# A change to a kernel

A Trainium2 kernel in raw Bass. Each change is traced through the code before it is run; then its result is given, and at the end why.

## The inputs

From the reference program:

~~~python
D_MODEL = 1024
BATCH = 1
SEQ = 512
DEPTH = 2
GRID_W = 64
CTX_LEN = 256
N_MIXERS = 2
N_ATT = (DEPTH + 1) // 2
N_RWKV = DEPTH // 2
HEAD_DIM = 64
ATT_Q_HEADS = D_MODEL // HEAD_DIM
ATT_KV_HEADS = ATT_Q_HEADS // 4
ATT_GROUP = ATT_Q_HEADS // ATT_KV_HEADS
WINDOW = 128
BLOCK = 128
ROPE_BASE = 10000.0
RWKV_HEADS = D_MODEL // HEAD_DIM
DECAY_LORA = 64
ICLR_LORA = 64
GATE_LORA = 128
D_FF = 4 * D_MODEL
NORM_EPS = 1e-6
GN_EPS = 64e-5
NEG_INF = -1e30
F32 = jnp.float32
PLE_DIM = 256
N_EVEN = (DEPTH + 1) // 2
N_ODD = DEPTH // 2
DA_HEADS = 4
DA_HEAD_DIM = 64
DA_V_DIM = 2 * DA_HEAD_DIM
DA_QK_WIDTH = DA_HEADS * 2 * DA_HEAD_DIM
DA_WIDTH = DA_HEADS * DA_V_DIM
HG_HEADS = 4
HG_KDIM = 128
HG_VDIM = 128
HG_KWIDTH = HG_HEADS * HG_KDIM
HG_WIDTH = HG_HEADS * HG_VDIM
HG_CHUNK = 64
DL_HEADS = 16
DL_HEAD_DIM = D_MODEL // DL_HEADS
DL_PAIRS = ((128, 1), (512, 4), (2048, 16))
FFN_DIM = 4 * D_MODEL
ROPE_THETA = 500000.0
ROT_DIM = 64 // 4
ALPHA = (2 * DEPTH) ** 0.25
def setup_inputs(seed=0):
    out = dict(first_inputs(seed))
    for name, value in second_inputs(seed + 1).items():
        if name != "x":
            out[name + "_2"] = value
    return out
def setup_inputs(seed=0):
    import zlib
    import numpy as np
    out = dict(_drawn_inputs(seed))
    spreads = {}
    factors = {'ada_b': 2.792,
     'att_q_gain': 8.0,
     'att_k_gain': 8.0,
     'att_sink': 8.0,
     'rwkv_w1': 5.484,
     'rwkv_w2': 5.829,
     'rwkv_gn_g': 3.213,
     'rwkv_gn_b': 46.947,
     'da_lambda_2': 5.601,
     'da_subln_g_2': 64.0,
     'hg_lb_logits_2': 26.859,
     'hg_norm_g_2': 64.0,
     'ple_norm_g_2': 4.297,
     'ln1_g_2': 4.101,
     'ln1_b_2': 4.279,
     'ln2_g_2': 4.182,
     'ln2_b_2': 4.528}
    for name, (base, spread) in spreads.items():
        noise = np.random.default_rng([zlib.crc32(name.encode()), seed]).standard_normal(out[name].shape)
        drawn = base * np.exp(spread * noise) if base else spread * noise
        out[name] = jnp.asarray(drawn.astype(out[name].dtype))
    for name, factor in factors.items():
        out[name] = (out[name] * factor).astype(out[name].dtype)
    return out
~~~

## The kernel

This version passes the check below. Parts that the changes do not touch are left out, as marked.

~~~python
from contextlib import ExitStack
import numpy as np
import concourse.bass as bass
from concourse import mybir
P = 128
F32 = mybir.dt.float32
F32R = mybir.dt.float32r
ALU = mybir.AluOpType
ACT = mybir.ActivationFunctionType
AX = mybir.AxisListType
MUL, ADD, SUB, MAX, MIN = ALU.mult, ALU.add, ALU.subtract, ALU.max, ALU.min
T = 512
TC = 256
TT = T + TC
# ... lines 15 to 23 left out
    at = 0
# ... lines 25 to 35 left out
class Sig:
# ... lines 37 to 39 left out
    def up(self, *key, by=1):
        self.n += by
        assert not self.final or self.value[key] == self.n, (self.name, key)
        self.value[key] = self.n
        return self.sem, by
    def at(self, *key):
        assert not self.final or key in self.value, (self.name, key)
        return self.sem, self.value.get(key, 1)
# ... lines 48 to 51 left out
    def also(self, *key):
        self.value[key] = self.n
# ... lines 54 to 98 left out
    for p, (_, stage, kc) in enumerate(PANELS):
# ... lines 100 to 110 left out
UNITS, PUNITS, FIRST = _units()
def program(nc, ins, out_d, scratch):
    ctx = ExitStack()
    uid = [0]
    def alloc(stack, shape, dt=F32, name="t"):
        uid[0] += 1
        return stack.enter_context(nc.sbuf_tensor(f"{name}{uid[0]}", shape, dt))
    sigs = []
    def sig(name):
        sigs.append(Sig(ctx, nc, name))
        return sigs[-1]
    def after(e, *done):
        for s in done:
            e.wait_ge(*s.all())
    B = [ctx.enter_context(nc.psum_tensor(f"ps{i}", [P, 512], F32)) for i in range(8)]
# ... lines 126 to 129 left out
    SPLIT0 = (alloc(ctx, [P, 8, P], F32R, "whi"), alloc(ctx, [P, 8, P], F32R, "wlo"))
# ... lines 131 to 137 left out
    SPLIT = {}
    def split_buffers(stage, st, n=2):
        SPLIT[stage] = [SPLIT0] + [(alloc(st, [P, 8, P], F32R, "whi"), alloc(st, [P, 8, P], F32R, "wlo"))
                                   for _ in range(n)]
# ... lines 142 to 167 left out
    def act_hi(e, u):
        p, kc, m, _, held, _ = UNITS[u]
        w = RW[p % RING][:, :].rearrange("p (k n) -> p k n", k=kc)[:, :, m * P:m * P + P]
        if m == 0:
            e.wait_ge(*w_in[p % RING].at(p))
        if held is not None:
            e.wait_ge(*unit_done[PANELS[UNITS[held][0]][1]].at("unit", held))
        e.activation(unit(u)[0][:, 0:kc, :], w, ACT.Copy).then_inc(*w_hi.up(u))
    def dve_lo(e, u):
        p, kc, m, _, _, _ = UNITS[u]
        w = RW[p % RING][:, :].rearrange("p (k n) -> p k n", k=kc)[:, :, m * P:m * P + P]
        hi, lo = unit(u)
        e.wait_ge(*w_hi.at(u))
        e.tensor_tensor(lo[:, 0:kc, :], w, hi[:, 0:kc, :].bitcast(F32), SUB).then_inc(*w_lo.up(u))
    def pe_tile(e, u, out, x):
        kc = UNITS[u][1]
        hi, lo = unit(u)
        e.wait_ge(*w_lo.at(u))
        for k in range(kc):
            xh, xl = x(k)
            e.matmul(out, hi[:, k, :], xh, start=k == 0, stop=False)
            e.matmul(out, lo[:, k, :], xh, start=False, stop=False)
            last = e.matmul(out, hi[:, k, :], xl, start=False, stop=k == kc - 1)
        return last
    c_in, v_in, x_in, r_in, cs_in = sig("cst_in"), sig("vec_in"), sig("x_in"), sig("ctx_in"), sig("tables0_in")
    sc_ac, sc_dv = sig("silu_exp"), sig("silu_dve")
    stS = ExitStack()
    SG = alloc(stS, [P, 2, T], name="sg")
    stC = ExitStack()
    CR = alloc(stC, [P, 8, TC], name="ctx")
# ... lines 198 to 208 stand in the diff
        e.dma_start(VEC[:, :], ins["vec"]).then_inc(*v_in.up("vec", by=16))
        e.dma_start(X[:, :, :], ins["xT"].rearrange("p (k t) -> p k t", k=8)).then_inc(*x_in.up("x", by=16))
        e.dma_start(CR[:, :, :], ins["ctxT"].rearrange("p (k t) -> p k t", k=8)).then_inc(*r_in.up("ctx", by=16))
        e.dma_start(CS[:, :, :], ins["cs0"].rearrange("p (a t) -> p a t", a=2)).then_inc(*cs_in.up("cs", by=16))
# ... lines 213 to 230 left out
    ad_mm, ad_tr, ad_ac, ad_dv = sig("ada_row_mm"), sig("ada_tr"), sig("ada_row"), sig("ada_add")
# ... lines 232 to 253 left out
    def ada_row(e, n):
# ... lines 255 to 257 left out
        e.activation(AROW[n % 2][:, :], ada_bank(n)[0:2, 0:256], ACT.Copy).then_inc(*ad_ac.up(n))
# ... lines 259 to 270 left out
            e.wait_ge(*ad_dv.at("one", l, which))
            e.tensor_tensor(m, m, vec(f"n{which + 1}{l}", 0, 8).unsqueeze(2).broadcast_to([P, 8, 2]),
                            MUL).then_inc(*ad_dv.up("mod", l, which))
    class Norm:
# ... lines 275 to 281 stand in the diff
            self.moved = [x for x in order if x[0] > 0]
        def sums(self, s):
            o, n, _ = self.segs[s]
            return self.A[:, o:o + n]
        def tile_act(self, e, i, ready):
# ... lines 287 to 290 left out
            else:
                j = self.moved.index((k, s))
                q = self.Q[j % 4][:, 0:self.segs[s][1]]
                if j > 3:
                    e.wait_ge(*self.dv.at("sum", *self.moved[j - 4]))
            e.activation(q, self.src(k, self.segs[s]), ACT.Square).then_inc(*self.ac.up("sq", k, s))
        def tile_dve(self, e, i, ready):
# ... lines 298 to 301 left out
            e.wait_ge(*self.ac.at("sq", k, s))
            if k > 1:
                e.wait_ge(*self.dv.at("sum", k - 1, s))
            e.tensor_tensor(self.sums(s), self.sums(s), self.Q[j % 4][:, 0:self.segs[s][1]],
                            ADD).then_inc(*self.dv.up("sum", k, s))
        def total(self, e, s):
            e.wait_ge(*self.dv.at("sum", 7, s))
# ... lines 309 to 317 left out
        def act_step(self, e, i):
# ... lines 319 to 324 left out
            if i > 0:
# ... lines 326 to 328 left out
                e.activation(self.hi[:, k, o:o + n], self.Q[(i - 1) % 4][:, 0:n],
                             ACT.Copy).then_inc(*self.ac.up("hi", s, k))
        def dve_step(self, e, i):
            if i < len(self.steps):
                s, k = self.steps[i]
                if k == 0:
                    e.wait_ge(*self.ac.at("r", s))
                if i < 4:
                    e.wait_ge(*self.dv.at("sum", *self.moved[-1]))
                else:
                    e.wait_ge(*self.dv.at("lo", *self.steps[i - 4]))
                n = self.segs[s][1]
                e.tensor_tensor(self.Q[i % 4][:, 0:n], self.src(k, self.segs[s]), self.sums(s),
                                MUL).then_inc(*self.dv.up("mul", s, k))
            if i > 1:
                s, k = self.steps[i - 2]
                o, n, _ = self.segs[s]
                e.wait_ge(*self.ac.at("hi", s, k))
                e.tensor_tensor(self.lo[:, k, o:o + n], self.Q[(i - 2) % 4][:, 0:n], self.hi[:, k, o:o + n].bitcast(F32),
                                SUB).then_inc(*self.dv.up("lo", s, k))
        def parts(self, e, s, x):
            def part(k):
                e.wait_ge(*self.dv.at("lo", s, k))
# ... lines 352 to 366 stand in the diff
    QTILES = [(0, 0), (1, 0), (0, 1), (1, 1)] + [(m, s) for m in range(2, 10) for s in range(2)]
    QNEXT = {0: 2, 3: 3, **{2 * m: m + 2 for m in range(2, 10)}}
    VTILES = [(m, s) for m in range(2) for s in range(2)]
    def qk_dst(t):
        m, s = QTILES[t]
        o, n, _ = BOTH[s]
        return QT[:, m, o:o + n] if m < 8 else KT[:, m - 8, o:o + n]
    def qk_gain(t):
        return vec("qg") if QTILES[t][0] < 8 else vec("kg")
    def hsrc(hi, lo, sg):
        return lambda k: (hi[:, k, sg[0]:sg[0] + sg[1]], lo[:, k, sg[0]:sg[0] + sg[1]])
    def ada0_pe(e):
# ... lines 379 to 382 left out
        n0.total(e, 0)
        n0.total(e, 1)
        ada_tr(e, 7)
    def ada0_act(e):
        for n in range(8):
            if n == 7:
                act_hi(e, QU)
# ... lines 390 to 421 left out
    def qkv_pe(e):
        def norm(t):
            n = BOTH[QTILES[t][1]][1]
            e.wait_ge(*qk_ac.at("sq", t))
            if t > 1:
                e.wait_ge(*qk_ac.at("ln", t - 2))
            e.matmul(B[4 + t % 2][:, 0:n], BONES, SQ[t % 2][:, 0:n], start=True, stop=True).then_inc(*qk_mm.up("norm", t))
        def rope(t):
            if QTILES[t][1] == 1:
                return
            e.wait_ge(*qk_dv.at("gain", t))
            if t > 0:
                e.wait_ge(*qk_dv.at("sin", max(x for x in range(t) if QTILES[x][1] == 0)))
            e.matmul(B[6][:, :], PERM[0], QR[t % 2][:, :], start=True, stop=True).then_inc(*qk_mm.up("rope", t))
        for t, (m, s) in enumerate(QTILES):
# ... lines 437 to 439 left out
            pe_tile(e, QU + m, B[t % 4][:, 0:BOTH[s][1]], x if m else n0.parts(e, s, x)).then_inc(
# ... lines 441 to 456 left out
    def qkv_vtr(e, t):
        e.wait_ge(*qk_ac.at("vcopy", t))
        if t > 0:
            e.wait_ge(*qk_dv.at("v", t - 1))
        else:
            e.wait_ge(*qk_ac.at("ln", 19))
        for b in range(BOTH[VTILES[t][1]][1] // P):
            i = e.transpose(B[4][:, b * P:b * P + P], VTMP[t % 2][:, b * P:b * P + P], ID)
# ... lines 465 to 467 left out
    def qkv_act(e):
        def norm(t):
            n = BOTH[QTILES[t][1]][1]
            r = RR[t % 2][:, 0:n]
            e.wait_ge(*qk_mm.at("norm", t))
            if t > 1:
                e.wait_ge(*qk_dv.at("gain", t - 2))
# ... lines 475 to 477 left out
        for t, (m, s) in enumerate(QTILES):
            n = BOTH[s][1]
            q, sq = QR[t % 2][:, 0:n], SQ[t % 2][:, 0:n]
            if t in QNEXT:
                act_hi(e, QU + QNEXT[t])
# ... lines 483 to 488 stand in the diff
                    e.wait_ge(*qk_mm.at("rope", t - 2))
            e.activation(q, B[t % 4][:, 0:n], ACT.Copy).then_inc(*qk_ac.up("copy", t))
            e.wait_ge(*qk_ac.at("copy", t))
            e.activation(sq, q, ACT.Square).then_inc(*qk_ac.up("sq", t))
        norm(19)
        for t, (m, s) in enumerate(VTILES):
            n = BOTH[s][1]
            e.wait_ge(*qk_mm.at(*(("unit", QU + 10 + m) if s else ("vtile", t))))
# ... lines 497 to 502 stand in the diff
            n = BOTH[s][1]
            q, d = QR[t % 2][:, 0:n], qk_dst(t)
            e.wait_ge(*qk_ac.at("r", t))
            i = e.scalar_tensor_tensor(out=d if s else q, in0=q, scalar=qk_gain(t), in1=RR[t % 2][:, 0:n], op0=MUL, op1=MUL)
            i.then_inc(*qk_dv.up("gain", t))
            if s:
                qk_dv.also("out", t)
        def rope(t):
            if QTILES[t][1] == 1:
                return
            q, sq, d = QR[t % 2][:, :], SQ[t % 2][:, :], qk_dst(t)
            e.wait_ge(*qk_dv.at("gain", t))
            e.tensor_tensor(d, q, CS[:, 0, :], MUL).then_inc(*qk_dv.up("cos", t))
            e.wait_ge(*qk_mm.at("rope", t))
            e.tensor_tensor(sq, B[6][:, :], CS[:, 1, :], MUL).then_inc(*qk_dv.up("sin", t))
            e.wait_ge(*qk_dv.at("sin", t))
            e.tensor_tensor(d, d, sq, ADD).then_inc(*qk_dv.up("out", t))
        e.wait_ge(*cs_in.all())
        for t, (m, s) in enumerate(QTILES):
            if t in QNEXT:
                dve_lo(e, QU + QNEXT[t])
# ... lines 524 to 526 left out
                rope(t - 2)
        gain(19)
        rope(18)
        for t, (m, s) in enumerate(VTILES):
            o, n, _ = BOTH[s]
# ... lines 532 to 549 stand in the diff
    ABASE = [sum(len(x) for x in ATILES[:n]) for n in range(NAU)]
    AWIN = {ABASE[n] + j: ATILES[n][j][2] < 4 for n in range(NAU) for j in range(len(ATILES[n]))}
    TBASE = [sum(len(AUNITS[x][2]) for x in range(n)) for n in range(NAU)]
    def att_score_read(e, t):
        if t >= 0:
            e.wait_ge(*(at_dv if AWIN[t] else at_ac).at("score", t))
# ... lines 556 to 567 stand in the diff
            e.wait_ge(*at_dv.at("prob", n, 3))
            nb = len(blocks)
            for j in range(nb + 2):
                if j < nb:
                    t = TBASE[n] + j
                    if t > 1:
                        e.wait_ge(*at_ac.at("pt", t - 2))
                    for i in range(4):
                        x = e.transpose(B[4 + t % 2][:, i * P:i * P + P], S4[n % 3][:, i, j * P:j * P + P], ID)
                    x.then_inc(*at_mm.up("tr", t))
# ... lines 578 to 587 stand in the diff
        for n in range(NAU + 2):
            if 0 < n < 17:
                ada_tr(e, 7 + n)
            if n < NAU:
                scores(n)
# ... lines 593 to 596 left out
    def att_act(e):
        def scores(n):
            for j, (i, i0, b0, cnt) in enumerate(ATILES[n]):
# ... lines 600 to 602 left out
                e.wait_ge(*at_mm.at("score", t))
                if n > 2:
                    e.wait_ge(*at_mm.at("s4", n - 3))
                e.activation(S4[n % 3][:, i, i0 * P:(i0 + cnt) * P], B[t % 4][:, 0:cnt * P], ACT.Copy,
                             scale=0.125).then_inc(*at_ac.up("score", t))
        def soft(n):
            nb, s, sm = len(AUNITS[n][2]), S4[n % 3], NSM[:, n % 3, :, :]
            e.wait_ge(*at_dv.at("neg", n))
            for i in range(4):
                e.activation(s[:, i, 0:nb * P], s[:, i, 0:nb * P], ACT.Exp, bias=sm[:, i, 1:2],
                             accum_out=sm[:, i, 2:3]).then_inc(*at_ac.up("exp", n, i))
            e.wait_ge(*at_dv.at("es", n))
            e.activation(sm[:, :, 3], sm[:, :, 3], ACT.Exp).then_inc(*at_ac.up("es", n))
        def out(n):
# ... lines 617 to 635 stand in the diff
            nb, s, sm = len(blocks), S4[n % 3], NSM[:, n % 3, :, :]
            for j, (i, i0, b0, cnt) in enumerate(ATILES[n]):
                t = ABASE[n] + j
                if not AWIN[t]:
                    continue
                e.wait_ge(*at_mm.at("score", t))
                if n > 2:
                    e.wait_ge(*at_mm.at("s4", n - 3))
                e.scalar_tensor_tensor(out=s[:, i, i0 * P:(i0 + cnt) * P], in0=B[t % 4][:, 0:cnt * P], scalar=0.125,
                                       in1=WM[:, mask:mask + cnt, :].rearrange("p a b -> p (a b)"), op0=MUL,
                                       op1=ADD).then_inc(*at_dv.up("score", t))
                at_dv.also("scores", n)
            if nw:
                e.wait_ge(*at_dv.at("scores", n))
            e.wait_ge(*at_ac.at("score", ABASE[n] + len(ATILES[n]) - 1))
            e.tensor_reduce(sm[:, :, 0], s[:, :, 0:nb * P], AX.X, MAX).then_inc(*at_dv.up("max", n))
            sk = VCOLS["sink"][0] + 4 * g
            e.wait_ge(*at_dv.at("max", n))
            e.tensor_tensor(sm[:, :, 1], sm[:, :, 0], VEC[:, sk:sk + 4], MAX).then_inc(*at_dv.up("smax", n))
            e.wait_ge(*at_dv.at("smax", n))
            e.tensor_scalar(sm[:, :, 1], sm[:, :, 1], -1.0, None, MUL).then_inc(*at_dv.up("neg", n))
        def soft(n):
            g, nb, s, sm = AUNITS[n][0], len(AUNITS[n][2]), S4[n % 3], NSM[:, n % 3, :, :]
            sk = VCOLS["sink"][0] + 4 * g
            e.wait_ge(*at_dv.at("neg", n))
            e.tensor_tensor(sm[:, :, 3], sm[:, :, 1], VEC[:, sk:sk + 4], ADD).then_inc(*at_dv.up("es", n))
            e.wait_ge(*at_ac.at("es", n))
            e.tensor_tensor(sm[:, :, 2], sm[:, :, 2], sm[:, :, 3], ADD).then_inc(*at_dv.up("den", n))
            e.wait_ge(*at_dv.at("den", n))
            e.reciprocal(sm[:, :, 2], sm[:, :, 2]).then_inc(*at_dv.up("rden", n))
            e.wait_ge(*at_dv.at("rden", n))
            for i in range(4):
                e.tensor_scalar(s[:, i, 0:nb * P], s[:, i, 0:nb * P], sm[:, i, 2:3], None,
# ... lines 669 to 690 stand in the diff
    class Proj:
        def __init__(self, u0, mm, ac, dv, src, segs, add, tail, then, ready=None):
            self.ready = ready
            self.u0, self.mm, self.ac, self.dv, self.src, self.segs, self.add = u0, mm, ac, dv, src, segs, add
# ... lines 695 to 713 left out
        def act(self, e):
            ns = len(self.segs)
            for m in range(9):
                if m < 6:
                    act_hi(e, self.u0 + m + 2)
                if m == 7:
                    for u in self.then:
                        act_hi(e, u)
# ... lines 722 to 724 left out
        def dve(self, e):
            ns = len(self.segs)
            for m in range(8):
                if m < 6:
                    dve_lo(e, self.u0 + m + 2)
                if m == 7:
                    for u in self.then:
                        dve_lo(e, u)
# ... lines 733 to 739 left out
    def gated(layer, part):
        def add(e, m, sg, b):
            d = res(m, sg)
            return e.scalar_tensor_tensor(out=d, in0=b, scalar=ADA[:, layer, part, m, sg[2]:sg[2] + 1], in1=d,
# ... lines 744 to 766 stand in the diff
            self.norm, self.tail, self.then, self.bank_read = norm, tail, then, bank_read
            self.stage, self.src, self.segs, self.gate, self.alpha, self.tick = stage, src, segs, gate, alpha, tick
            self.mm, self.ac, self.dv = sig(stage + "_mm"), sig(stage + "_act"), sig(stage + "_dve")
            unit_done[stage] = self.mm
            n_all = sum(s[1] for s in segs)
            self.HH, self.HL = HH, HL
            self.HD = [(alloc(st, [P, 4, n_all], F32R, "dh"), alloc(st, [P, 4, n_all], F32R, "dl")) for _ in range(2)]
            self.R = [alloc(st, [P, T], name="relu") for _ in range(2)]
            self.u0 = FIRST[stage]
# ... lines 776 to 783 left out
            for x in order:
                self.tiles.append(x + (f,))
# ... lines 786 to 799 left out
        def pe(self, e):
            for t, (kind, q, m, s, u, f) in enumerate(self.tiles):
# ... lines 802 to 809 left out
                else:
                    x = hsrc(*self.HD[q % 2], self.segs[s])
                    if m == 0 and s == 0:
                        e.wait_ge(*self.dv.at("slice", q))
# ... lines 814 to 818 left out
        def act(self, e):
            for t, (kind, q, m, s, u, f) in enumerate(self.tiles):
# ... lines 821 to 827 left out
                    self.tail.tile_act(e, t - 1 - self.end, self.dv.at("add", t - 1))
                if kind == "f":
                    r = self.R[f % 2][:, 0:n]
                    e.wait_ge(*self.mm.at(*self.key(t)))
                    if f > 1:
                        e.wait_ge(*self.dv.at("lo", f - 2))
                    e.activation(r, B[t % 6][:, 0:n], ACT.Relu).then_inc(*self.ac.up("relu", f))
                    e.wait_ge(*self.dv.at("sq", f))
                    if q > 1 and m == 0:
                        e.wait_ge(*self.mm.at("slice", q - 2))
                    e.activation(self.HD[q % 2][0][:, m, o:o + n], r, ACT.Copy).then_inc(*self.ac.up("hi", f))
# ... lines 839 to 841 left out
                self.tail.tile_act(e, t - self.end, self.dv.at("add", t))
        def dve(self, e):
            for t, (kind, q, m, s, u, f) in enumerate(self.tiles):
# ... lines 845 to 852 left out
                    self.tail.tile_dve(e, t - 1 - self.end, self.dv.at("add", t - 1))
                if kind == "f":
# ... lines 855 to 857 left out
                    e.tensor_tensor(r, r, r, MUL).then_inc(*self.dv.up("sq", f))
                    e.wait_ge(*self.ac.at("hi", f))
                    e.tensor_tensor(dl[:, m, o:o + n], r, dh[:, m, o:o + n].bitcast(F32),
                                    SUB).then_inc(*self.dv.up("lo", f))
# ... lines 862 to 875 left out
                self.tail.tile_dve(e, t - self.end, self.dv.at("add", t))
# ... lines 877 to 891 left out
    n1.hi, n1.lo = HH0, HL0
# ... lines 893 to 953 left out
        o, n, _ = sg
        return FE[o // CH:(o + n) // CH, :, idx, m, :].rearrange("c p t -> p c t")
    def ft_key(g, i, s):
        segs, u = MIXES[g][1], FU + MIXES[g][3] + i
# ... lines 958 to 966 left out
    def feat_pe(e):
        after(e, mlp0.dv)
        for s, sg in enumerate(BOTH):
            o, n, c = sg
            for k in range(8):
                e.wait_ge(*fn_ac.at("sq", s, k))
                e.matmul(B[s][:, 0:n], ONES, H[:, k, o:o + n], start=k == 0, stop=k == 7).then_inc(*fn_mm.up(s, k))
        def tile(g, i, s):
# ... lines 975 to 980 left out
            hi, lo = unit(u)
# ... lines 982 to 1046 left out
    def feat_act(e):
        after(e, mlp0.mm, mlp0.dv, ad_dv)
        for s, sg in enumerate(BOTH):
            o, n, c = sg
            for k in range(8):
                e.activation(H[:, k, o:o + n], res(k, sg), ACT.Square).then_inc(*fn_ac.up("sq", s, k))
# ... lines 1053 to 1067 left out
        def mix(g):
            mu, segs, nu, u0 = MIXES[g]
            a, z = segs[0][0], segs[-1][0] + segs[-1][1]
            for k in range(8):
# ... lines 1072 to 1074 left out
                e.activation(XMH[:, k, a:z], MX[k % 2][:, a:z], ACT.Copy).then_inc(*ft_ac.up("mix", g, k))
# ... lines 1076 to 1085 left out
        for s, (o, n, c) in enumerate(BOTH):
            e.wait_ge(*ft_mm.at(*ft_key(1, 0, s)))
            e.activation(LR[1][:, o:o + n], B[ft_bank(1, 0, s)][0:64, 0:n], ACT.Copy).then_inc(*ft_ac.up("evac", 1, 0, s))
        nexthi(1, 0)
        mix(2)
        for i in range(2):
            e.wait_ge(*ft_mm.at(*ft_key(2, i, 0)))
            e.activation(SG[:, i, :], B[ft_bank(2, i, 0)][:, :], ACT.Sigmoid).then_inc(*ft_ac.up("evac", 2, i, 0))
# ... lines 1094 to 1097 left out
        e.activation(A2[:, :], RW[p % RING][0:64, 1024:2048], ACT.Copy).then_inc(*ft_ac.up("a2"))
        for h in range(2):
            e.activation(TM[10 + h], RW[p % RING][:, h * T:h * T + T], ACT.Copy).then_inc(*ft_ac.up("w2", h))
        mix(3)
        e.wait_ge(*ft_dv.at("nb"))
        for i in range(8):
            e.wait_ge(*ft_mm.at(*ft_key(3, i, 0)))
            e.activation(BS[:, i, :], B[ft_bank(3, i, 0)][:, :], ACT.Copy).then_inc(*ft_ac.up("evac", 3, i, 0))
# ... lines 1106 to 1443 left out
    def blocks(t):
        return t.rearrange("d a p n -> (d a p) n")[:, 0:16 * CH].rearrange("p (i t) -> p i t", t=CH)[:, :, 0:16]
    def heads(t, d, par):
# ... lines 1447 to 1449 left out
        for seg, d, i, _ in SEGS:
# ... lines 1451 to 1938 left out
                    e.tensor_tensor(a0[:, :], a0[:, :], a[:, :], ADD).then_inc(*rd_dv.up("sum", n))
                    e.wait_ge(*rd_ac.at("hi", m))
                    e.tensor_tensor(RL[:, m, :], a0[:, :], RH[:, m, :].bitcast(F32), SUB).then_inc(*rd_dv.up("lo", m))
# ... lines 1942 to 2047 left out
    class Ffn:
        def __init__(self, l, dv):
            self.l, self.before, self.tail, self.then = l, dv, None, ()
            st = ExitStack()
# ... lines 2052 to 2054 left out
            Q = [alloc(st, [P, T], name="lq") for _ in range(3)]
            A, M, R = [alloc(st, [P, T], name="l" + x) for x in "amr"]
# ... lines 2057 to 2228 left out
    AAS = [[alloc(stE, [P, CH], name="aa") for _ in range(2)] for _ in range(2)]
# ... lines 2230 to 2256 left out
    DUNITS = [(h, qb) for qb in range(4) for h in range(4)]
# ... lines 2258 to 2272 left out
    def even_pe(e):
# ... lines 2274 to 2292 left out
        def scores(n):
            h, qb = DUNITS[n]
# ... lines 2295 to 2302 left out
        def out(n):
            h, qb = DUNITS[n]
# ... lines 2305 to 2337 left out
        def head(h, s):
            x_ = h % 2
            QP, KP, QO, KS = HW[x_]
            def intra(c):
                A, b = AAS[x_][c // 2 % 2], hbank(h, "a", c)
# ... lines 2343 to 2383 left out
    def even_act(e):
# ... lines 2385 to 2403 left out
        def soft(n):
            S, sm, nk = S2[n % 3], NS2[:, n % 3, :, :], DUNITS[n][1] * P + P
            e.wait_ge(*da_dv.at("neg", n))
            for c in range(2):
                e.activation(S[:, c, 0:nk], S[:, c, 0:nk], ACT.Exp, bias=sm[:, 1, c:c + 1],
                             accum_out=sm[:, 2, c:c + 1]).then_inc(*da_ac.up("exp", n, c))
        def out(n):
            qb = DUNITS[n][1]
# ... lines 2412 to 2497 left out
    def even_dve(e):
# ... lines 2499 to 2527 left out
        def scores(n):
            h, qb = DUNITS[n]
# ... lines 2530 to 2543 left out
        def soft(n):
            S, sm, nk = S2[n % 3], NS2[:, n % 3, :, :], DUNITS[n][1] * P + P
            e.wait_ge(*da_ac.at("exp", n, 1))
            e.reciprocal(sm[:, 2, 0:2], sm[:, 2, 0:2]).then_inc(*da_dv.up("rden", n))
            e.wait_ge(*da_dv.at("rden", n))
            e.tensor_tensor(sm[:, 2, 1:2], sm[:, 2, 1:2], SM[:, 4:5], MUL).then_inc(*da_dv.up("lden", n))
            e.wait_ge(*da_dv.at("lden", n))
            e.tensor_scalar(S[:, 0, 0:nk], S[:, 0, 0:nk], sm[:, 2, 0:1], None, MUL).then_inc(*da_dv.up("p0", n))
            e.wait_ge(*da_dv.at("p0", n))
            e.scalar_tensor_tensor(out=S[:, 0, 0:nk], in0=S[:, 1, 0:nk], scalar=sm[:, 2, 1:2], in1=S[:, 0, 0:nk],
                                   op0=MUL, op1=ADD).then_inc(*da_dv.up("prob", n))
        def out(n):
            h, qb = DUNITS[n]
# ... lines 2557 to 2576 left out
        e.tensor_tensor(L3[:, 1, :], lb2[:, 0, :], L3[:, 0, :], SUB).then_inc(*ev_dv.up("lba"))
        e.tensor_tensor(L3[:, 2, :], lb2[:, 1, :], L3[:, 0, :], SUB).then_inc(*ev_dv.up("lb1"))
# ... lines 2579 to 2587 left out
        for t in range(12, 28):
            dve_lo(e, EU + t + 2)
            m, bk = t % 4, B[t % 4]
            if t < 16 or t >= 24:
                e.wait_ge(*ev_ac.at("sig", t))
# ... lines 2593 to 2608 left out
        def head(h, s):
# ... lines 2610 to 2613 left out
            def intra(c):
                A, bk = AAS[x][c // 2 % 2], hbank(h, "a", c)
# ... lines 2616 to 2621 left out
                e.copy_predicated(A[r0:r0 + hf, 0:CH], MU[r0:r0 + hf, 0:CH], bk[r0:r0 + hf, 0:CH]).then_inc(
# ... lines 2623 to 2625 left out
            if s == 0:
# ... lines 2627 to 2631 left out
                e.tensor_tensor(c3(QP[:, :]), bc, bc[:, :, CH // 2 - 1:CH // 2].broadcast_to([P, 8, CH]),
                                SUB).then_inc(*hg_dv.up("qp", h))
                e.tensor_tensor(c3(KS[:, :]), bc[:, :, CH - 1:CH].broadcast_to([P, 8, CH]), bc,
                                SUB).then_inc(*hg_dv.up("ks", h))
# ... lines 2636 to 2667 left out
        for k in range(8):
            e.wait_ge(*ev_ac.at("hi", k))
            e.tensor_tensor(EXL[:, k, :], EOM[:, k, :], EXH[:, k, :].bitcast(F32), SUB).then_inc(*ev_dv.up("lo", k))
# ... lines 2671 to 2693 left out
    LUNITS = [(g, qb) for g in range(4) for qb in range(4)]
# ... lines 2695 to 2714 left out
    def odd_pe(e):
# ... lines 2716 to 2731 left out
        def scores(n, half):
            g, qb = LUNITS[n]
# ... lines 2734 to 2737 left out
            for i in (2 * half, 2 * half + 1):
                rows = slice(64 * (i % 2), 64 * (i % 2) + 64)
                if 4 * n + i > 1:
                    e.wait_ge(*dl_dv.at("score", (4 * n + i - 2) // 4, (i - 2) % 4))
                e.matmul(B[i % 2][:, 0:nk], Q8[g % 2][rows, i // 2, qb * P:qb * P + P], K8[g % 2][rows, i // 2, 0:nk],
                         start=True, stop=True).then_inc(*dl_mm.up("score", n, i))
        def out(n):
            g, qb = LUNITS[n]
# ... lines 2746 to 2750 left out
            for b in range(qb + 1):
                t = LBASE[n] + b
                if t > 1:
                    e.wait_ge(*dl_ac.at("pt", t - 2))
# ... lines 2755 to 2760 left out
            e.wait_ge(*dl_ac.at("pt", LBASE[n] + qb))
# ... lines 2762 to 2780 left out
    def odd_act(e):
        e.preload_act_table_set(LN_EXP)
        after(e, ffn0.mm, ffn0.dv)
        e.dma_start(OCS[:, :, :], ins["cs1"].rearrange("p (a t) -> p a t", a=2)).then_inc(*od_in.up("cs", by=16))
        e.dma_start(OMK[:, :, :], ins["mk"].rearrange("p (a t) -> p a t", a=4)).then_inc(*od_in.up("mk", by=16))
        act_hi(e, OU + 1)
        def tile(t):
# ... lines 2788 to 2793 left out
            e.activation(dst[:, :], B[5 + t % 2][:, :], ACT.Copy).then_inc(*od_ac.up("tile", t))
            act_hi(e, OU + t + 2)
        def soft(n):
            S, sm, nk = D4[n % 3], DNS[:, n % 3, :, :], LUNITS[n][1] * P + P
            e.wait_ge(*dl_dv.at("neg", n))
            for c in range(4):
                e.activation(S[:, c, 0:nk], S[:, c, 0:nk], ACT.Exp, bias=sm[:, 1, c:c + 1],
                             accum_out=sm[:, 2, c:c + 1]).then_inc(*dl_ac.up("exp", n, c))
        def out(n):
            g, qb = LUNITS[n]
            for b in range(qb + 1):
# ... lines 2805 to 2808 left out
                e.activation(DP[n % 2][:, b, :], B[2 + t % 2][:, :], ACT.Copy).then_inc(*dl_ac.up("pt", t))
            e.wait_ge(*dl_mm.at("o", n))
            e.activation(OOM[:, 2 * g:2 * g + 2, qb * P:qb * P + P], B[4][:, 0:256].rearrange(
                "p (a b) -> p a b", b=P), ACT.Copy).then_inc(*dl_ac.up("o", n))
        def high(k):
            e.activation(OXH[:, k, :], OOM[:, k, :], ACT.Copy).then_inc(*od_ac.up("hi", k))
# ... lines 2815 to 2831 left out
        e.wait_ge(*od_dv.at("lo", 7))
        ffn1.load(e)
        pj_odo.act(e)
    def odd_dve(e):
        dve_lo(e, OU + 1)
        e.wait_ge(*od_in.all())
        def turn(t):
# ... lines 2839 to 2847 left out
            if g > 1:
                e.wait_ge(*dl_mm.at("score", 4 * g - 5, 3))
# ... lines 2850 to 2853 left out
        def scores(n):
            qb = LUNITS[n][1]
# ... lines 2856 to 2859 left out
            for i in range(4):
                e.wait_ge(*dl_mm.at("score", n, i))
                e.scalar_tensor_tensor(out=S[:, i, 0:nk], in0=B[i % 2][:, 0:nk], scalar=0.125,
                                       in1=OMK[:, 3 - qb:4, :].rearrange("p a b -> p (a b)"), op0=MUL,
                                       op1=ADD).then_inc(*dl_dv.up("score", n, i))
            e.wait_ge(*dl_dv.at("score", n, 3))
# ... lines 2866 to 2868 left out
        def soft(n):
            S, sm, nk = D4[n % 3], DNS[:, n % 3, :, :], LUNITS[n][1] * P + P
            e.wait_ge(*dl_ac.at("exp", n, 3))
            e.reciprocal(sm[:, 2, :], sm[:, 2, :]).then_inc(*dl_dv.up("rden", n))
            e.wait_ge(*dl_dv.at("rden", n))
            for i in range(4):
                e.tensor_scalar(S[:, i, 0:nk], S[:, i, 0:nk], sm[:, 2, i:i + 1], None, MUL).then_inc(
                    *dl_dv.up("prob", n, i))
        def low(k):
            e.wait_ge(*od_ac.at("hi", k))
            e.tensor_tensor(OXL[:, k, :], OOM[:, k, :], OXH[:, k, :].bitcast(F32), SUB).then_inc(*od_dv.up("lo", k))
# ... lines 2880 to 2926 left out
    def vector_program(e):
# ... lines 2928 to 2930 left out
        att_dve(e)
# ... lines 2932 to 2935 left out
        read_dve(e)
        mlp1_dve(e)
        even_dve(e)
        ffn0.dve(e)
# ... lines 2940 to 2945 stand in the diff
    def sync_program(e):
        sp_panels(e, PIDX["loraB"])
        feat_sp(e)
        scan_sp(e)
# ... lines 2950 to 2954 left out
        after(e, o_out)
# ... lines 2956 to 3145 left out
        "at": nc.dram_tensor("s_at", (8, P, TT), dt, kind="Internal").ap(),
# ... lines 3147 to 3159 left out
~~~

## The check

Each version is built for the chip and then run in the instruction-level simulator with its race detector on. The run must end, and the outputs must be finite and agree with the reference within bounds. A version can fail by a data race, a semaphore race, a deadlock, NaN or inf, wrong values, a read of memory that it has not written, or a refusal by the build. The simulator fills memory that was never written with NaN and refuses most reads of bytes that still belong to an earlier tile.

## Change 1, to the kernel above

~~~diff
--- before.py
+++ after.py
@@ -198,11 +198,15 @@
     def res(k, sg):
         return X[:, k, :] if sg[2] == 0 else CR[:, k, :]
     stA = ExitStack()
-    KT = alloc(stA, [P, 2, TT], name="kt")
     VT = alloc(stA, [P, 6, 256], name="v")
     QT = alloc(stA, [P, 8, TT], name="qt")
-    CS = alloc(stA, [P, 2, T], name="cs")
     WM = alloc(stA, [P, 3, P], name="wm")
+    KW = alloc(stA, [P, 44, P], F32R, "kw")
+    KX = [KW[:, 12 * i:12 * i + 12, :].rearrange("p (a b) c -> p a (b c)", a=2) for i in range(2)]
+    KL = KW[:, 24:36, :].rearrange("p (a b) c -> p a (b c)", a=2)
+    QS = [KW[:, 36 + 4 * i:40 + 4 * i, :] for i in range(2)]
+    st2 = ExitStack()
+    CS = alloc(st2, [P, 2, T], name="cs")
     def start_act(e):
         e.preload_act_table_set(LN_EXP)
         e.dma_start(CST[:, :, :], ins["cst"].rearrange("p (a b) -> p a b", a=5)).then_inc(*c_in.up("cst", by=16))
@@ -275,7 +279,7 @@
         def __init__(self, name, st, src, hi, lo, segs, layer, which, banks, order):
             self.mm, self.ac, self.dv = sig(name + "_sum"), sig(name + "_act"), sig(name + "_dve")
             self.Q = [alloc(st, [P, T], name="nq") for _ in range(4)]
-            self.A = alloc(st, [P, sum(g[1] for g in segs)], name="na")
+            self.A = alloc(st, [P, T * len(segs)], name="na")
             self.src, self.hi, self.lo, self.segs = src, hi, lo, segs
             self.layer, self.which, self.banks, self.order = layer, which, banks, order
             self.steps = [(s, k) for s in range(len(segs)) for k in range(8)]
@@ -352,15 +356,21 @@
                 return x(k)
             return part
     TILEWISE = [(k, s) for k in range(8) for s in range(2)]
-    st2 = ExitStack()
+    KT = alloc(st2, [P, 2, TT], name="kt")
     split_buffers("qkv", st2)
     HH, HL = alloc(st2, [P, 8, TT], F32R, "hh"), alloc(st2, [P, 8, TT], F32R, "hl")
     n0 = Norm("norm0", st2, res, HH, HL, BOTH, 0, 0, (6, 4), [(k, s) for s in range(2) for k in range(8)])
-    SQ = [alloc(st2, [P, T], name="sq") for _ in range(2)]
-    QR = [alloc(st2, [P, T], name="qr") for _ in range(2)]
-    RR = [alloc(st2, [P, T], name="rr") for _ in range(2)]
-    VTMP = [alloc(st2, [P, T], name="vtmp") for _ in range(2)]
+    SQ, QR = n0.Q[0:2], n0.Q[2:4]
+    RR = [n0.A[:, 0:T], n0.A[:, T:2 * T]]
+    VTMP = [SG[:, 0, :], SG[:, 1, :]]
     st2.close()
+    HALF = [slice(0, 64), slice(64, P)]
+    at_mm, at_ac, at_dv, at_po = sig("att_mm"), sig("att_act"), sig("att_dve"), sig("att_pool")
+    AUNITS = []
+    for qb in range(6):
+        blk = [b for b in (qb - 1, qb, qb + 1) if 0 <= b < 4] if qb < 4 else []
+        for g in range(4):
+            AUNITS.append((g, qb * P, blk + [4, 5], len(blk), 1 if qb == 0 else 0))
     qk_mm, qk_ac, qk_dv = sig("qkv_mm"), sig("qkv_act"), sig("qkv_dve")
     unit_done["qkv"] = qk_mm
     QU = FIRST["qkv"]
@@ -483,6 +493,8 @@
             if t > 0:
                 norm(t - 1)
             e.wait_ge(*qk_mm.at(*tile_key(t, m, s, QU)))
+            if t == 0:
+                e.wait_ge(*n0.dv.at("lo", *n0.steps[-1]))
             if t > 1:
                 e.wait_ge(*qk_dv.at("out", t - 2))
                 if QTILES[t - 2][1] == 0:
@@ -497,6 +509,25 @@
             if t > 1:
                 e.wait_ge(*qk_mm.at("vtr", t - 2))
             e.activation(VTMP[t % 2][:, 0:n], B[t % 4][:, 0:n], ACT.Copy).then_inc(*qk_ac.up("vcopy", t))
+            if t == 0:
+                e.wait_ge(*qk_dv.at("out", 18))
+            if t < 2:
+                for g in (2 * t, 2 * t + 1):
+                    rows, other = HALF[g % 2], HALF[1 - g % 2]
+                    e.activation(KX[g % 2][rows, t, :], KT[rows, t, :], ACT.Copy).then_inc(*at_ac.up("kh", g))
+                    e.wait_ge(*at_ac.at("kh", g))
+                    e.activation(KX[g % 2][other, t, :], KX[g % 2][rows, t, :].bitcast(F32),
+                                 ACT.Copy).then_inc(*at_ac.up("kx", g))
+            if t == 2:
+                for n in range(2):
+                    queries(e, n)
+    def queries(e, n):
+        g, q0 = AUNITS[n][0], AUNITS[n][1]
+        rows = HALF[g % 2]
+        if n > 1:
+            e.wait_ge(*at_mm.at("scores", n - 2))
+        e.activation(QS[n % 2][rows, :, :], QT[rows, 4 * (g // 2):4 * (g // 2) + 4, q0:q0 + P],
+                     ACT.Copy).then_inc(*at_ac.up("qh", n))
     def qkv_dve(e):
         def gain(t):
             m, s = QTILES[t]
@@ -532,18 +563,18 @@
             e.wait_ge(*qk_mm.at("vtr", t))
             e.tensor_copy(VT[:, o // P:(o + n) // P, m * P:m * P + P],
                           B[4][:, 0:n].rearrange("p (a b) -> p a b", b=P)).then_inc(*qk_dv.up("v", t))
-    O = alloc(stA, [P, 8, TT], name="o")
+            if t < 2:
+                for g in (2 * t, 2 * t + 1):
+                    rows = HALF[g % 2]
+                    e.wait_ge(*at_ac.at("kh", g))
+                    e.tensor_tensor(KL[rows, t, :], KT[rows, t, :], KX[g % 2][rows, t, :].bitcast(F32),
+                                    SUB).then_inc(*at_dv.up("kl", g))
+    OH, OL = alloc(stA, [P, 8, TT], F32R, "oh"), alloc(stA, [P, 8, TT], F32R, "ol")
     st2 = ExitStack()
     S4 = [alloc(st2, [P, 4, 640], name="s4") for _ in range(3)]
-    PT = [alloc(st2, [P, 5, 512], name="pt") for _ in range(2)]
+    PT = [alloc(st2, [P, 512], name="pt") for _ in range(3)] + [SG[:, 0, :], SG[:, 1, :]]
     NSM = alloc(st2, [P, 3, 4, 8], name="nsm")
     st2.close()
-    at_mm, at_ac, at_dv = sig("att_mm"), sig("att_act"), sig("att_dve")
-    AUNITS = []
-    for qb in range(6):
-        blk = [b for b in (qb - 1, qb, qb + 1) if 0 <= b < 4] if qb < 4 else []
-        for g in range(4):
-            AUNITS.append((g, qb * P, blk + [4, 5], len(blk), 1 if qb == 0 else 0))
     NAU = len(AUNITS)
     ATILES = [[(i,) + r for i in range(4) for r in (([(0, blocks[0], nw)] if nw else []) + [(nw, 4, 2)])]
               for _, _, blocks, nw, _ in AUNITS]
@@ -556,12 +587,19 @@
     def att_pe(e):
         def scores(n):
             g, q0, blocks, nw, mask = AUNITS[n]
-            rows = slice(64 * (g % 2), 64 * (g % 2) + 64)
+            rows = HALF[g % 2]
+            if n < 4:
+                e.wait_ge(*at_ac.at("kx", g))
+                e.wait_ge(*at_dv.at("kl", g))
+            e.wait_ge(*at_po.at("ql", n))
             for j, (i, i0, b0, cnt) in enumerate(ATILES[n]):
                 t = ABASE[n] + j
+                keys = slice(b0 * P, (b0 + cnt) * P)
                 att_score_read(e, t - 4)
-                e.matmul(B[t % 4][:, 0:cnt * P], QT[rows, 4 * (g // 2) + i, q0:q0 + P],
-                         KT[rows, g // 2, b0 * P:(b0 + cnt) * P], start=True, stop=True).then_inc(*at_mm.up("score", t))
+                e.matmul(B[t % 4][:, 0:cnt * P], QS[n % 2][:, i, :], KX[g % 2][:, g // 2, keys], start=True, stop=False)
+                e.matmul(B[t % 4][:, 0:cnt * P], QS[n % 2][rows, i, :], KL[rows, g // 2, keys], start=False,
+                         stop=True).then_inc(*at_mm.up("score", t))
+            at_mm.also("scores", n)
         def out(n):
             g, q0, blocks, nw, mask = AUNITS[n]
             rows = slice(64 * (g % 2), 64 * (g % 2) + 64)
@@ -578,10 +616,10 @@
                     if j == nb - 1:
                         at_mm.also("s4", n)
                 if j == 2 and n > 0:
-                    e.wait_ge(*at_dv.at("o", n - 1))
+                    e.wait_ge(*at_dv.at("ol", n - 1))
                 if j > 1:
                     e.wait_ge(*at_ac.at("pt", TBASE[n] + j - 2))
-                    x = e.matmul(B[6][rows, :], VT[:, blocks[j - 2], 64 * g:64 * g + 64], PT[n % 2][:, j - 2, :],
+                    x = e.matmul(B[6][rows, :], VT[:, blocks[j - 2], 64 * g:64 * g + 64], PT[j - 2][:, :],
                                  start=j == 2, stop=j == nb + 1)
             x.then_inc(*at_mm.up("o", n))
         after(e, qk_dv, qk_ac)
@@ -617,19 +655,39 @@
             for j in range(len(AUNITS[n][2])):
                 t = TBASE[n] + j
                 e.wait_ge(*at_mm.at("tr", t))
-                if n > 1:
-                    e.wait_ge(*at_mm.at("o", n - 2))
-                e.activation(PT[n % 2][:, j, :], B[4 + t % 2][:, :], ACT.Copy).then_inc(*at_ac.up("pt", t))
+                if n > 0:
+                    e.wait_ge(*at_mm.at("o", n - 1))
+                e.activation(PT[j][:, :], B[4 + t % 2][:, :], ACT.Copy).then_inc(*at_ac.up("pt", t))
+        def high(n):
+            g, q0 = AUNITS[n][0], AUNITS[n][1]
+            rows = HALF[g % 2]
+            e.wait_ge(*at_mm.at("o", n))
+            e.activation(OH[rows, 4 * (g // 2):4 * (g // 2) + 4, q0:q0 + P],
+                         B[6][rows, :].rearrange("p (a b) -> p a b", a=4), ACT.Copy).then_inc(*at_ac.up("oh", n))
         after(e, qk_mm, qk_dv)
         for n in range(NAU + 2):
             if n < NAU:
                 scores(n)
             if n > 1:
                 out(n - 2)
+            if 0 < n < NAU - 1:
+                queries(e, n + 1)
             if 0 < n <= NAU:
                 soft(n - 1)
+            if n >= NAU:
+                act_hi(e, FIRST["wo"] + n - NAU)
             if n < 16:
                 ada_row(e, 8 + n)
+            if n > 1:
+                high(n - 2)
+    def att_pool(e):
+        e.wait_ge(*qk_dv.at("out", 18))
+        for n in range(NAU):
+            g, q0 = AUNITS[n][0], AUNITS[n][1]
+            rows, other = HALF[g % 2], HALF[1 - g % 2]
+            e.wait_ge(*at_ac.at("qh", n))
+            e.tensor_tensor(QS[n % 2][other, :, :], QT[rows, 4 * (g // 2):4 * (g // 2) + 4, q0:q0 + P],
+                            QS[n % 2][rows, :, :].bitcast(F32), SUB).then_inc(*at_po.up("ql", n))
     def att_dve(e):
         def scores(n):
             g, q0, blocks, nw, mask = AUNITS[n]
@@ -669,22 +727,24 @@
                                 MUL).then_inc(*at_dv.up("prob", n, i))
         def out(n):
             g, q0, blocks, nw, mask = AUNITS[n]
-            rows = slice(64 * (g % 2), 64 * (g % 2) + 64)
-            e.wait_ge(*at_mm.at("o", n))
-            e.tensor_copy(O[rows, 4 * (g // 2):4 * (g // 2) + 4, q0:q0 + P],
-                          B[6][rows, :].rearrange("p (a b) -> p a b", a=4)).then_inc(*at_dv.up("o", n))
+            rows = HALF[g % 2]
+            heads = slice(4 * (g // 2), 4 * (g // 2) + 4)
+            e.wait_ge(*at_ac.at("oh", n))
+            e.tensor_tensor(OL[rows, heads, q0:q0 + P], B[6][rows, :].rearrange("p (a b) -> p a b", a=4),
+                            OH[rows, heads, q0:q0 + P].bitcast(F32), SUB).then_inc(*at_dv.up("ol", n))
         after(e, qk_mm, qk_dv)
         for n in range(NAU + 2):
             if 0 < n < 17:
                 ada_add(e, 7 + n)
             if n < NAU:
                 scores(n)
+            if 0 < n <= NAU:
+                soft(n - 1)
+            if n >= NAU:
+                dve_lo(e, FIRST["wo"] + n - NAU)
             if n > 1:
                 out(n - 2)
-            if 0 < n <= NAU:
-                soft(n - 1)
-    split_buffers("wo", stA)
-    OH, OL = alloc(stA, [P, 8, TT], F32R, "oh"), alloc(stA, [P, 8, TT], F32R, "ol")
+    SPLIT["wo"] = [SPLIT0, (KW[:, 0:8, :], KW[:, 8:16, :]), (KW[:, 16:24, :], KW[:, 24:32, :])]
     stA.close()
     wo_mm, wo_ac, wo_dv = sig("wo_mm"), sig("wo_act"), sig("wo_dve")
     unit_done["wo"] = wo_mm
@@ -744,23 +804,12 @@
                                           op0=MUL, op1=ADD)
         return add
     def wo_act(e):
-        after(e, at_mm, at_dv)
-        for u in range(2):
-            act_hi(e, FIRST["wo"] + u)
-        for k in range(8):
-            e.activation(OH[:, k, :], O[:, k, :], ACT.Copy).then_inc(*wo_ac.up("hi", k))
         pj_wo.act(e)
     def wo_dve(e):
-        after(e, at_mm, at_dv)
         e.wait_ge(*ad_dv.at(23))
-        for u in range(2):
-            dve_lo(e, FIRST["wo"] + u)
-        for k in range(8):
-            e.wait_ge(*wo_ac.at("hi", k))
-            e.tensor_tensor(OL[:, k, :], O[:, k, :], OH[:, k, :].bitcast(F32), SUB).then_inc(*wo_dv.up("lo", k))
         pj_wo.dve(e)
     def wo_pe(e):
-        e.wait_ge(*wo_dv.at("lo", 7))
+        after(e, at_dv)
         pj_wo.pe(e)
     class Mlp:
         def __init__(self, stage, src, segs, st, HH, HL, gate, alpha, tick, norm, tail=None, then=(), bank_read=None):
@@ -2940,6 +2989,7 @@
         odd_dve(e)
         ffn1.dve(e)
     def pool_program(e):
+        att_pool(e)
         feat_pool(e)
         scan_pool(e)
         read_pool(e)
~~~

### Trace

1. Hunks in order.
   - KT and CS leave stA. KW [P,44,P] F32R enters it, cut into KX (2×12 slabs), KL (12) and QS (2×4). CS opens a new st2.
   - Norm's A grows to T per segment.
   - KT joins st2. SQ, QR and RR become views of n0.Q and n0.A, and VTMP becomes SG. AUNITS moves up and `at_po` is new.
   - qkv_act gains a wait on n0's last "lo", the KX copies and `queries`. qkv_dve gains the KL subtracts.
   - O becomes OH/OL. PT becomes three tiles plus SG.
   - Scores become two F32R matmuls into B[t % 4]. PT is indexed by block.
   - ACT gains `high`, `queries` and two wo splits. Pool gains att_pool.
   - DVE's `out` subtracts from B[6] and moves after `soft`. wo's SPLIT reuses KW. The wo prologue shrinks, and pool_program calls att_pool.

2. Shapes. 12 slabs of 128 as "p (a b) c -> p a (b c)", a=2, give [P,2,768], and TT is 768. KX takes 0:24, KL 24:36, QS 36:40 and 40:44, so all 44 slabs are used once. A is 1024 wide for two segments; sums reach at most 768, and RR[1] is 512:1024. All fit.

3. Does ACT overwrite norm0's Q or A while the norm still uses them? The first QR write is at t=0, after `e.wait_ge(*n0.dv.at("lo", *n0.steps[-1]))`. The last "lo" on DVE follows every "mul", which reads A, and waits for the "hi" that reads Q. SQ and RR come later on ACT. Could that wait hang? The printed loop of qkv_act from line 483 has no act_step, and PE's tile 0 already needs norm0's "lo" through `n0.parts`. Where act_step is called is left out. The reuse is ordered.

4. The V tiles. At t=0 ACT issues vcopy 0, then waits `qk_dv.at("out", 18)`. DVE issues gain(19), then rope(18), so that count also covers tiles 16, 17 and 19. Could PE's rope(18) need a later vcopy? PE's rope calls are not printed. But vtr(1) waits for "v" 0, which DVE issues after rope(18). In the passing code rope(18) therefore had to precede vtr(1) on PE, and vtr(0) waits for vcopy 0 and "ln" 19, both issued before the new wait. No cycle follows.

5. KX. At t=0, g=0 and 1 copy KT[rows,0]; at t=1, g=2 and 3 copy KT[rows,1]. So t equals g//2, as scores index it. The copy to the other half waits for "kh" of g. DVE's KL subtract waits for the same "kh" and reads the same rows. At t=2 ACT runs queries 0 and 1, with QT complete through "out" 18. Every byte scores reads in KX, KL and the `rows` half of QS therefore has a writer, and Pool writes the `other` half.

6. Arithmetic. `rows` of QS hold Q-high, `other` holds Q-low, and KX holds K-high in both halves. The 128-row matmul gives Qh·Kh + Ql·Kh; the 64-row one adds Qh·Kl. start is True then False on the same columns, which matches the PSUM rule in the Trainium skill (page "PSUM — Partial Sum Buffer"): the first matmul clears the bits and the next accumulates. Both operands are F32R in both.

   Two TensorE writes from different row tiles into one bank can collide. Here the first matmul uses all row groups, and the 64-row one shares rows with it, so they are not separate row tiles. Neighbouring units with the other `rows` write the same four banks, but `att_score_read(e, t - 4)` first has PE wait for the reader of the last score tile in B[t % 4].

7. QS reuse. n%2 equals g%2, so a buffer keeps one row half. For n=2, ACT waits `at_mm.at("scores", 0)`, writes the high half, and Pool waits "qh" 2. Scores 0 had waited "ql" 0, so Pool's read of the old high half is over. For n=23, queries(23) runs at ACT's n=22 and needs only scores 21. Pool touches SBUF alone; its output lies 64 partitions from its inputs. Whether GpSimd's `tensor_tensor` may shift like that the Trainium skill does not say plainly; this remains a risk.

8. PT. Unit n writes PT[j] after `at_mm.at("o", n - 1)`, so all five tiles have been read. nb is at most 5. SG's earlier use as VTMP ends before `after(e, qk_mm, qk_dv)`. The printed feat stage writes SG later.

9. B[6]. ACT's `high` waits "o" n; DVE's "ol" waits "oh" n; PE's next start, at j=2, waits "ol" n-1. The bank has one user at a time, and DVE has one PSUM input there.

10. Progress. Take n=10: DVE runs scores 10, soft 9, out 8; out 8 needs ACT's high 8 at the end of its n=10. ACT's high 8 needs PE's out 8, which needs "ol" 7 from DVE's n=9, and "prob" 8 from DVE's soft 8, also n=9. ACT's soft 9 needs "es" 9, issued by DVE before out 8. At n=24 DVE's dve_lo waits ACT's act_hi, which follows ACT's soft 23, whose DVE side precedes dve_lo. PE lines 593 to 596 are left out; nothing printed closes a cycle.

11. OH and OL lie where CS, KT, the qkv splits and part of HH were. `high(0)` waits "o" 0, which needs "prob" 0 on at_dv, the counter KL raised earlier; KL's reads of KT are therefore done. ACT's own KT copies raised "kh", which KL waited for. The S4, PT and NSM regions follow `after(e, qk_mm, qk_dv)`.

12. wo splits into KW. At n=24 ACT's act_hi follows soft(23), whose wait on "neg" 23 needs every score tile of unit 23 to have been read. All reads of KX and KL are finished, whichever buffer the unit maps to. DVE's low half waits `w_hi`. QS slabs 36:44 are untouched.

13. Removed waits. wo_act loses `after(e, at_mm, at_dv)`, but `high(23)` waits "o" 23, and PE now has `after(e, at_dv)`, which covers OL and, through "oh", OH. Later stages that allocate from stA's base may overlap KW while wo still reads it: dead bytes at the base are VT 6144 + QT 24576 + WM 1536 = 32256 before KW, where 42496 + 24576 of O were dead before. norm1's and the next split buffers' places are left out. Four Q tiles, A and two split pairs come to 8192 + 4096 + 16384 = 28672, which would fit, but their order is not shown.

14. Space. The qkv stage ends at 54784 + 88064 = 142848 bytes above stA's base, against 135680 before, so it grows by 7168. The rest of the partition is not printed. CS opening st2 before other allocations may matter to the allocator, which cannot be seen.

15. Weighing. No printed line gives a fault. The riskiest new access is the reuse of KW for wo's weights while scores might read it, closed by soft(23)'s wait on "neg" 23. What remains is unseen placement (step 13), Pool's partition shift and space. The forecast is a pass; a race over KW from an unseen allocation or a refusal are the next candidates.

Verdict before the run: it passes the check (chance of passing: 72 in 100).

### Result

The version passed the check.

## Why change 1 passed

A near version failed with a data race:

~~~text
RaceCondition: Single-core race (core 0)
READ(kt22) without proper synchronization with prior op WRITE(kt22) which is DVE instruction #121, but this READ is only synchronized with DVE instructions through #118.
Prior Instruction I-23083 : DVE TensorTensor wait:S[qkv_dve]>=49 out=[dt.float32@kt22_set+768:[[1536, 128], [1, 512]]] in=[dt.float32@kt22_set+768:[[1536, 128], [1, 512]], dt.float32@nq29_set:[[512, 128], [1, 512]]] op=AluOpType.add  update:S[qkv_dve]++1
Current Instruction I-30250 : ACT Activation out=[dt.float32r@kw20_set+768:[[5632, 64], [1, 768]]] in=[dt.float32@kt22_set+768:[[1536, 64], [1, 768]], 0, 1, 0] func=ActivationFunctionType.Copy  update:S[att_act]++1
~~~

From that version to this one:

~~~diff
--- before.py
+++ after.py
@@ -511,5 +511,5 @@
             e.activation(VTMP[t % 2][:, 0:n], B[t % 4][:, 0:n], ACT.Copy).then_inc(*qk_ac.up("vcopy", t))
             if t == 0:
-                e.wait_ge(*qk_dv.at("out", 19))
+                e.wait_ge(*qk_dv.at("out", 18))
             if t < 2:
                 for g in (2 * t, 2 * t + 1):
@@ -682,5 +682,5 @@
                 high(n - 2)
     def att_pool(e):
-        e.wait_ge(*qk_dv.at("out", 19))
+        e.wait_ge(*qk_dv.at("out", 18))
         for n in range(NAU):
             g, q0 = AUNITS[n][0], AUNITS[n][1]
~~~

The place most easily broken is ACT's copy `e.activation(KX[g % 2][rows, t, :], KT[rows, t, :], ACT.Copy)`, whose source DVE finishes out of tile order. Tile 18 is (9, 0) and tile 19 is (9, 1). DVE issues `gain(19)` and then `rope(18)`. For s = 1, `gain` itself records `qk_dv.also("out", t)`, so "out" 19 stands before "out" 18. There are 20 gains and 10 ropes of three increments, so `gain(19)` is increment 47 and rope 18 gives 48, 49 and 50.

`e.wait_ge(*qk_dv.at("out", 18))` waits for the last of these, hence for both tiles.

The near version waited for "out" 19, which is 47. Its message fits: the write waits for `S[qkv_dve]>=49` (the "sin" increment) and is DVE #121, while the read is ordered only through #118, three earlier. The read of `kt22_set+768` on 64 partitions into `kw20_set+768` is g = 2 at t = 1.

The deciding rule is in the code: a wait covers only increments up to its value, and "out" values do not rise with t. The message confirms it.

The second differing line guards Pool's QT, whose last tiles are 14 and 15; the message does not name it. That line changed alone was not run.

On a chip. No chip run of this version is shown, and a pass in the simulator leaves that open.

The trace in hindsight. Step 4 decided it: "DVE issues gain(19), then rope(18), so that count also covers tiles 16, 17 and 19". It asked about progress, though, and step 5 tied "out" 18 to QT, not to the KT read that the near version broke. 

Steps 3, 4, 10, 13 and 14 leaned on left-out lines. The pass settles, for the simulator, Pool's 64-partition shift (7), the unseen PE order (4, 10), the placement over KW (13) and the space (14). Step 15 named the reuse of KW as riskiest; the ordering it gives there is sound, but the near fault lay at the KX copy.

To carry over. When a new reader on another engine waits on one key of a counter, list the producer's issue order and check that the key has the highest value among all writes to the bytes read. In a software-pipelined loop the highest tile index need not finish last.
